# Rescheduling the overflow-block routing and gate computation inside the expert loops of the vector and tensor engines

A Trainium2 kernel in raw Bass, reviewed for correctness before it was run.

## The reference

~~~python
import jax, jax.numpy as jnp
from jax import lax
import numpy as np
D_MODEL = 1024
BATCH = 1
SEQ = 128
DEPTH = 2
DEC_BATCH = 1
DEC_SEQ = 256
PAST_LEN = 128
GRID_W = 64
CHUNK = 128
QBLOCK = 128
WINDOW = 128
ROPE_THETA = 10000.0
EPS = 1e-6
NEG_INF = -1e30
A_WIDTH = 512
A_GROUPS = 4
A_GDIM = A_WIDTH // A_GROUPS
B_HEADS = 8
B_KV_HEADS = 2
B_GROUP = B_HEADS // B_KV_HEADS
B_HEAD_DIM = 64
B_WIDTH = B_HEADS * B_HEAD_DIM
B_SCALE = B_HEAD_DIM ** -0.5
EVEN_IN = 2 * A_WIDTH + B_WIDTH + 2 * B_KV_HEADS * B_HEAD_DIM
EVEN_SPLIT = (A_WIDTH, 2 * A_WIDTH, 2 * A_WIDTH + B_WIDTH, 2 * A_WIDTH + B_WIDTH + B_KV_HEADS * B_HEAD_DIM)
C_HEADS = 16
C_Q_LORA = 384
C_KV_LORA = 256
C_NOPE = 64
C_ROPE = 32
C_QK = C_NOPE + C_ROPE
C_V = 64
C_SCALE = C_QK ** -0.5
ODD_IN = C_Q_LORA + C_KV_LORA + C_ROPE
N_GROUPS = 4
EXPERTS_PER_GROUP = 8
N_EXPERTS = N_GROUPS * EXPERTS_PER_GROUP
TOP_K = 2
D_EXPERT = 256
kernel_name = "hybrid_diffusion_prefix_trunk_step"
f32 = jnp.float32
def rms_norm(x, g):
    xf = x.astype(f32)
    y = xf * lax.rsqrt(jnp.mean(xf * xf, -1, keepdims=True) + EPS)
    return (y * g.astype(f32)).astype(x.dtype)
def layer_norm(x, g):
    xf = x.astype(f32)
    mu = jnp.mean(xf, -1, keepdims=True)
    var = jnp.mean(jnp.square(xf - mu), -1, keepdims=True)
    return ((xf - mu) * lax.rsqrt(var + EPS) * g.astype(f32)).astype(x.dtype)
def adaln(cond, w, b):
    m = jax.nn.silu(cond) @ w + b
    return jnp.split(m[..., None, :], 6, axis=-1)
def axial_angles(n, rot_dim):
    rows_count = n // GRID_W
    rows = jnp.repeat(jnp.arange(rows_count), GRID_W).astype(f32)
    cols = jnp.tile(jnp.arange(GRID_W), rows_count).astype(f32)
    d_axis = rot_dim // 2
    inv = ROPE_THETA ** (-jnp.arange(0, d_axis, 2, dtype=f32) / d_axis)
    ang = jnp.concatenate([rows[:, None] * inv, cols[:, None] * inv], -1)
    return jnp.cos(ang), jnp.sin(ang)
def apply_rope(x, cos, sin):
    xf = x.astype(f32).reshape(x.shape[:-1] + (x.shape[-1] // 2, 2))
    x1, x2 = xf[..., 0], xf[..., 1]
    c, s = cos[:, None, :], sin[:, None, :]
    out = jnp.stack([x1 * c - x2 * s, x1 * s + x2 * c], -1).reshape(x.shape)
    return out.astype(x.dtype)
def softmax_sink(s, sink):
    if sink is None:
        return jax.nn.softmax(s, -1)
    sk = sink.astype(f32)[None, :, :, None, None]
    m = jnp.maximum(jnp.max(s, -1, keepdims=True), sk)
    e = jnp.exp(s - m)
    return e / (jnp.sum(e, -1, keepdims=True) + jnp.exp(sk - m))
def dense_attention(q, k, v, scale, sink):
    bn, nq, kvh, grp, _ = q.shape
    dv = v.shape[-1]
    nb = nq // QBLOCK
    kf, vf = k.astype(f32), v.astype(f32)
    qb = jnp.moveaxis(q.reshape(bn, nb, QBLOCK, kvh, grp, q.shape[-1]), 1, 0)
    def one(qi):
        s = jnp.einsum('bqkgd,bskd->bkgqs', qi.astype(f32), kf) * scale
        p = softmax_sink(s, sink)
        return jnp.einsum('bkgqs,bskd->bqkgd', p, vf).astype(v.dtype)
    o = lax.map(one, qb)
    return jnp.moveaxis(o, 0, 1).reshape(bn, nq, kvh * grp * dv)
def window_attention(q, k, v, kc, vc, scale, sink):
    bn, n, kvh, grp, dh = q.shape
    dv = v.shape[-1]
    nb = n // QBLOCK
    span = QBLOCK + 2 * WINDOW
    pad = ((0, 0), (WINDOW, WINDOW), (0, 0), (0, 0))
    kp = jnp.pad(k, pad).astype(f32)
    vp = jnp.pad(v, pad).astype(f32)
    kcf, vcf = kc.astype(f32), vc.astype(f32)
    qb = jnp.moveaxis(q.reshape(bn, nb, QBLOCK, kvh, grp, dh), 1, 0)
    def one(args):
        qi, start = args
        kw = lax.dynamic_slice_in_dim(kp, start, span, axis=1)
        vw = lax.dynamic_slice_in_dim(vp, start, span, axis=1)
        qpos = start + jnp.arange(QBLOCK)
        kpos = start - WINDOW + jnp.arange(span)
        valid = (jnp.abs(qpos[:, None] - kpos[None, :]) <= WINDOW) & (kpos >= 0) & (kpos < n)
        qf = qi.astype(f32)
        s_loc = jnp.where(valid, jnp.einsum('bqkgd,bskd->bkgqs', qf, kw) * scale, NEG_INF)
        s_ctx = jnp.einsum('bqkgd,bskd->bkgqs', qf, kcf) * scale
        p = softmax_sink(jnp.concatenate([s_loc, s_ctx], -1), sink)
        o = (jnp.einsum('bkgqs,bskd->bqkgd', p[..., :span], vw)
             + jnp.einsum('bkgqs,bskd->bqkgd', p[..., span:], vcf))
        return o.astype(v.dtype)
    o = lax.map(one, (qb, jnp.arange(nb) * QBLOCK))
    return jnp.moveaxis(o, 0, 1).reshape(bn, n, kvh * grp * dv)
def chunk_gmlp(u, v, g_vnorm, w_s, b_s):
    bn, n, _ = u.shape
    u = jax.nn.gelu(u)
    v = layer_norm(jax.nn.gelu(v), g_vnorm)
    vc = v.reshape(bn, n // CHUNK, CHUNK, A_GROUPS, A_GDIM)
    mixed = jnp.einsum('gts,bnsgc->bntgc', w_s, vc) + b_s.T[None, None, :, :, None]
    return u * mixed.reshape(bn, n, A_WIDTH)
def even_mixer(h, p, rope, ctx):
    bn, n, _ = h.shape
    z = h @ p['w_in']
    u, v, q, k, vv = jnp.split(z, EVEN_SPLIT, axis=-1)
    a_out = chunk_gmlp(u, v, p['g_vnorm'], p['w_s'], p['b_s'])
    q = rms_norm(q.reshape(bn, n, B_HEADS, B_HEAD_DIM), p['g_q'])
    k = rms_norm(k.reshape(bn, n, B_KV_HEADS, B_HEAD_DIM), p['g_k'])
    vv = vv.reshape(bn, n, B_KV_HEADS, B_HEAD_DIM)
    sink = p['sink'].reshape(B_KV_HEADS, B_GROUP)
    if ctx is None:
        b_out = dense_attention(q.reshape(bn, n, B_KV_HEADS, B_GROUP, B_HEAD_DIM), k, vv, B_SCALE, sink)
        state = (k, vv)
    else:
        cos, sin = rope
        q = apply_rope(q, cos, sin)
        k = apply_rope(k, cos, sin)
        b_out = window_attention(q.reshape(bn, n, B_KV_HEADS, B_GROUP, B_HEAD_DIM), k, vv,
                                 ctx[0], ctx[1], B_SCALE, sink)
        state = None
    return jnp.concatenate([a_out, b_out], -1) @ p['w_o'], state
def mla_expand(ckv, kpe, w_ukv, g_k):
    bn, n, _ = ckv.shape
    kv = (ckv @ w_ukv).reshape(bn, n, C_HEADS, C_NOPE + C_V)
    k_nope, v = kv[..., :C_NOPE], kv[..., C_NOPE:]
    k = jnp.concatenate([k_nope, jnp.broadcast_to(kpe[:, :, None, :], (bn, n, C_HEADS, C_ROPE))], -1)
    return rms_norm(k, g_k), v
def rope_tail(x, cos, sin):
    return jnp.concatenate([x[..., :C_NOPE], apply_rope(x[..., C_NOPE:], cos, sin)], -1)
def odd_mixer(h, p, rope, ctx):
    bn, n, _ = h.shape
    z = h @ p['w_in']
    cq, ckv, kpe = jnp.split(z, (C_Q_LORA, C_Q_LORA + C_KV_LORA), axis=-1)
    q = (rms_norm(cq, p['g_qa']) @ p['w_uq']).reshape(bn, n, C_HEADS, C_QK)
    q = rms_norm(q, p['g_q'])
    ckv = rms_norm(ckv, p['g_kva'])
    k, v = mla_expand(ckv, kpe, p['w_ukv'], p['g_k'])
    if ctx is None:
        out = dense_attention(q[:, :, :, None, :], k, v, C_SCALE, None)
        state = (ckv, kpe)
    else:
        cos, sin = rope
        q = rope_tail(q, cos, sin)
        k = rope_tail(k, cos, sin)
        kc, vc = mla_expand(ctx[0], ctx[1], p['w_ukv'], p['g_k'])
        out = dense_attention(q[:, :, :, None, :], jnp.concatenate([kc, k], 1),
                              jnp.concatenate([vc, v], 1), C_SCALE, None)
        state = None
    return out @ p['w_o'], state
def hier_moe(h, p):
    bn, n, d = h.shape
    t = h.reshape(-1, d)
    lg = (t @ p['w_rg']).astype(f32) + p['b_rg'].astype(f32)
    pg = jax.nn.softmax(lg, -1)
    _, gsel = lax.top_k(lg, 1)
    gmask = jax.nn.one_hot(gsel[:, 0], N_GROUPS, dtype=f32)
    pg_sel = jnp.sum(pg * gmask, -1)
    le = ((t @ p['w_re']).astype(f32) + p['b_re'].astype(f32)).reshape(-1, N_GROUPS, EXPERTS_PER_GROUP)
    pe = jax.nn.softmax(jnp.einsum('tg,tge->te', gmask, le), -1)
    wk, ik = lax.top_k(pe, TOP_K)
    wk = wk / jnp.sum(wk, -1, keepdims=True)
    w_grp = jnp.sum(jax.nn.one_hot(ik, EXPERTS_PER_GROUP, dtype=f32) * wk[..., None], 1)
    gate = (gmask[:, :, None] * pg_sel[:, None, None] * w_grp[:, None, :]).reshape(-1, N_EXPERTS)
    h1 = jnp.einsum('td,edf->tef', t, p['w1'])
    h3 = jnp.einsum('td,edf->tef', t, p['w3'])
    hh = jax.nn.silu(h1) * h3 * gate[:, :, None].astype(t.dtype)
    return jnp.einsum('tef,efd->td', hh, p['w2']).reshape(bn, n, d)
def trunk_layer(x, cond, p, mixer, rope, ctx):
    sh1, sc1, g1, sh2, sc2, g2 = adaln(cond, p['w_ada'], p['b_ada'])
    h = rms_norm(x, p['g_norm1']) * (1 + sc1) + sh1
    y, state = mixer(h, p, rope, ctx)
    x = x + g1 * y
    h = rms_norm(x, p['g_norm2']) * (1 + sc2) + sh2
    x = x + g2 * hier_moe(h, p)
    return x, state
def setup_inputs(seed: int = 0) -> dict:
    key = jax.random.key(seed)
    ks = iter(jax.random.split(key, 64))
    def nrm(shape, s):
        return jax.random.normal(next(ks), shape, f32) * s
    def gain(n):
        return 1.0 + nrm((n,), 0.1)
    D = D_MODEL
    inp = {}
    inp['x_prompt'] = nrm((BATCH, SEQ, D), 1.0)
    inp['x_sample'] = nrm((DEC_BATCH, DEC_SEQ, D), 1.0)
    inp['cache_l0_k'] = nrm((DEC_BATCH, PAST_LEN, B_KV_HEADS, B_HEAD_DIM), 1.0)
    inp['cache_l0_v'] = nrm((DEC_BATCH, PAST_LEN, B_KV_HEADS, B_HEAD_DIM), 1.0)
    inp['cache_l1_ckv'] = nrm((DEC_BATCH, PAST_LEN, C_KV_LORA), 1.0)
    inp['cache_l1_kpe'] = nrm((DEC_BATCH, PAST_LEN, C_ROPE), 1.0)
    inp['c'] = nrm((DEC_BATCH, D), 1.0)
    inp['c_ctx'] = nrm((D,), 1.0)
    inp['l0_g_norm1'] = gain(D)
    inp['l0_g_norm2'] = gain(D)
    inp['l0_w_ada'] = nrm((D, 6 * D), 0.5 * D ** -0.5)
    inp['l0_b_ada'] = nrm((6 * D,), 0.05)
    inp['l0_w_in'] = nrm((D, EVEN_IN), D ** -0.5)
    inp['l0_g_vnorm'] = gain(A_WIDTH)
    inp['l0_w_s'] = nrm((A_GROUPS, CHUNK, CHUNK), CHUNK ** -0.5)
    inp['l0_b_s'] = 1.0 + nrm((A_GROUPS, CHUNK), 0.1)
    inp['l0_g_q'] = gain(B_HEAD_DIM)
    inp['l0_g_k'] = gain(B_HEAD_DIM)
    inp['l0_sink'] = nrm((B_HEADS,), 0.5)
    inp['l0_w_o'] = nrm((A_WIDTH + B_WIDTH, D), (A_WIDTH + B_WIDTH) ** -0.5)
    inp['l0_w_rg'] = nrm((D, N_GROUPS), D ** -0.5)
    inp['l0_b_rg'] = nrm((N_GROUPS,), 0.01)
    inp['l0_w_re'] = nrm((D, N_EXPERTS), D ** -0.5)
    inp['l0_b_re'] = nrm((N_EXPERTS,), 0.01)
    inp['l0_w1'] = nrm((N_EXPERTS, D, D_EXPERT), D ** -0.5)
    inp['l0_w3'] = nrm((N_EXPERTS, D, D_EXPERT), D ** -0.5)
    inp['l0_w2'] = nrm((N_EXPERTS, D_EXPERT, D), D_EXPERT ** -0.5)
    inp['l1_g_norm1'] = gain(D)
    inp['l1_g_norm2'] = gain(D)
    inp['l1_w_ada'] = nrm((D, 6 * D), 0.5 * D ** -0.5)
    inp['l1_b_ada'] = nrm((6 * D,), 0.05)
    inp['l1_w_in'] = nrm((D, ODD_IN), D ** -0.5)
    inp['l1_g_qa'] = gain(C_Q_LORA)
    inp['l1_w_uq'] = nrm((C_Q_LORA, C_HEADS * C_QK), C_Q_LORA ** -0.5)
    inp['l1_g_kva'] = gain(C_KV_LORA)
    inp['l1_w_ukv'] = nrm((C_KV_LORA, C_HEADS * (C_NOPE + C_V)), C_KV_LORA ** -0.5)
    inp['l1_g_q'] = gain(C_QK)
    inp['l1_g_k'] = gain(C_QK)
    inp['l1_w_o'] = nrm((C_HEADS * C_V, D), (C_HEADS * C_V) ** -0.5)
    inp['l1_w_rg'] = nrm((D, N_GROUPS), D ** -0.5)
    inp['l1_b_rg'] = nrm((N_GROUPS,), 0.01)
    inp['l1_w_re'] = nrm((D, N_EXPERTS), D ** -0.5)
    inp['l1_b_re'] = nrm((N_EXPERTS,), 0.01)
    inp['l1_w1'] = nrm((N_EXPERTS, D, D_EXPERT), D ** -0.5)
    inp['l1_w3'] = nrm((N_EXPERTS, D, D_EXPERT), D ** -0.5)
    inp['l1_w2'] = nrm((N_EXPERTS, D_EXPERT, D), D_EXPERT ** -0.5)
    return inp
def reference(x_prompt, x_sample, cache_l0_k, cache_l0_v, cache_l1_ckv, cache_l1_kpe, c, c_ctx,
              l0_g_norm1, l0_g_norm2, l0_w_ada, l0_b_ada, l0_w_in, l0_g_vnorm, l0_w_s, l0_b_s,
              l0_g_q, l0_g_k, l0_sink, l0_w_o, l0_w_rg, l0_b_rg, l0_w_re, l0_b_re, l0_w1, l0_w3, l0_w2,
              l1_g_norm1, l1_g_norm2, l1_w_ada, l1_b_ada, l1_w_in, l1_g_qa, l1_w_uq, l1_g_kva, l1_w_ukv,
              l1_g_q, l1_g_k, l1_w_o, l1_w_rg, l1_b_rg, l1_w_re, l1_b_re, l1_w1, l1_w3, l1_w2):
    p0 = dict(g_norm1=l0_g_norm1, g_norm2=l0_g_norm2, w_ada=l0_w_ada, b_ada=l0_b_ada, w_in=l0_w_in,
              g_vnorm=l0_g_vnorm, w_s=l0_w_s, b_s=l0_b_s, g_q=l0_g_q, g_k=l0_g_k, sink=l0_sink,
              w_o=l0_w_o, w_rg=l0_w_rg, b_rg=l0_b_rg, w_re=l0_w_re, b_re=l0_b_re,
              w1=l0_w1, w3=l0_w3, w2=l0_w2)
    p1 = dict(g_norm1=l1_g_norm1, g_norm2=l1_g_norm2, w_ada=l1_w_ada, b_ada=l1_b_ada, w_in=l1_w_in,
              g_qa=l1_g_qa, w_uq=l1_w_uq, g_kva=l1_g_kva, w_ukv=l1_w_ukv, g_q=l1_g_q, g_k=l1_g_k,
              w_o=l1_w_o, w_rg=l1_w_rg, b_rg=l1_b_rg, w_re=l1_w_re, b_re=l1_b_re,
              w1=l1_w1, w3=l1_w3, w2=l1_w2)
    params = [p0, p1]
    mixers = [even_mixer, odd_mixer]
    caches = [(cache_l0_k, cache_l0_v), (cache_l1_ckv, cache_l1_kpe)]
    n_lat = x_sample.shape[1]
    ropes = [axial_angles(n_lat, B_HEAD_DIM), axial_angles(n_lat, C_ROPE)]
    y_prompt = x_prompt
    states = []
    for l in range(DEPTH):
        y_prompt, st = trunk_layer(y_prompt, c_ctx, params[l], mixers[l % 2], None, None)
        states.append(st)
    y_sample = x_sample
    for l in range(DEPTH):
        y_sample, _ = trunk_layer(y_sample, c, params[l], mixers[l % 2], ropes[l % 2], caches[l])
    new_l0_k, new_l0_v = states[0]
    new_l1_ckv, new_l1_kpe = states[1]
    return (y_prompt, y_sample, new_l0_k, new_l0_v, new_l1_ckv, new_l1_kpe)
_drawn_inputs = setup_inputs
def setup_inputs(seed=0):
    import zlib
    import numpy as np
    out = dict(_drawn_inputs(seed))
    spreads = {}
    factors = {'cache_l0_k': 4.11,
     'cache_l0_v': 3.186,
     'cache_l1_ckv': 3.452,
     'cache_l1_kpe': 6.626,
     'l0_g_vnorm': 2.789,
     'l0_b_s': 2.99,
     'l0_g_q': 7.854,
     'l0_sink': 64.0,
     'l0_b_rg': 8.0,
     'l0_b_re': 8.0,
     'l1_g_qa': 7.929,
     'l1_g_q': 8.0,
     'l1_g_k': 8.0,
     'l1_b_rg': 49.655,
     'l1_b_re': 32.03}
    for name, (base, spread) in spreads.items():
        noise = np.random.default_rng([zlib.crc32(name.encode()), seed]).standard_normal(out[name].shape)
        drawn = base * np.exp(spread * noise) if base else spread * noise
        out[name] = __import__('jax').numpy.asarray(drawn.astype(out[name].dtype))
    for name, factor in factors.items():
        out[name] = (out[name] * factor).astype(out[name].dtype)
    return out
~~~

## The kernel before

This version passed the check below.

Parts that the change does not touch are left out, as marked.

~~~python
import math
from contextlib import ExitStack
import numpy as np
import concourse.bass as bass
from concourse import mybir
P = 128
D = 1024
KD = D // P
NT = 3
N_LAYERS = 2
EPS = 1e-6
NEG = -1e30
A_WIDTH = 512
A_GROUPS = 4
HD = 64
B_HEADS = 8
QKW = (B_HEADS + 2) * HD
EVEN_IN = 2 * A_WIDTH + QKW + 2 * HD
C_HEADS = 16
HALF = C_HEADS // 2
QK = 96
NOPE = 64
ROPE = 32
Q_LORA = 384
KV_LORA = 256
ODD_IN = Q_LORA + KV_LORA + ROPE
NG = 4
EPG = 8
NE = NG * EPG
DE = 256
SLOTS = 64
MAX_BLOCKS = NT * P // SLOTS
OVER = (2 * NT * P) // (SLOTS + 1)
NB = NE + 1 + OVER
RING = 12
SLOT = 2048
U_ADA = ((0, 12, 24), (32, 40))
U_WIN_UV = 8
U_WIN_QK = 20
U_WO = (48, 153)
U_MOE = (52, 157)
U_WIN1 = 145
U_UQ = 148
U_UKV = 151
S_MOE = (U_MOE[0] % RING, U_MOE[1] % RING)
HEAD = 20
EARLY = (4, 5)
OVER_GROUP = HEAD - len(EARLY)
MOE_UNITS = 3 * (NE + 1 - len(EARLY))
UV = 2 * A_WIDTH
QKV = EVEN_IN - UV
LOOPED = HEAD // 4 - 1
def group(e):
    return e if e < EARLY[0] else e - 2 if e < HEAD else e - 1
def used(unit):
    return unit + 1 if unit < U_MOE[0] else unit + 1 - MOE_UNITS
C_ID, C_TRI, C_SEL, C_MASK, C_R0, C_R1, C_IOTA, C_PRI, C_PRI4 = (
    0, 128, 256, 512, 768, 1024, 1152, 1217, 1249)
C_TOK, C_ROW, C_N = 1253, 1256, 1259
NOWHERE = 2048
RESULT_ROWS = 2 * NT * P
PAIRS = NE // 2
PARAM_COLUMNS = (("gvn", A_WIDTH), ("gqk", QKW), ("bsT", A_GROUPS), ("sink", B_HEADS), ("gkva", KV_LORA),
                 ("gqr", ROPE), ("gkr", ROPE), ("wr", N_LAYERS * KD * (NG + NE)),
                 ("br", N_LAYERS * (NG + NE)))
PARAM_AT = {name: sum(n for _, n in PARAM_COLUMNS[:i]) for i, (name, _) in enumerate(PARAM_COLUMNS)}
PARAM_N = sum(n for _, n in PARAM_COLUMNS)
G1_AT = 2 * KD + N_LAYERS * 48
COLS_N = G1_AT + 7
# ... lines 70 to 126 left out
SEMS = """cond_in x_in con_in late_in rows_in ov_turns_sp ov_turns_pool v_out cache_in ring_full0 ring_full1 ring_full2 ring_full3 ring_full4 ring_full5
# ... lines 128 to 139 left out
def trunk(nc, A, O, Y, M, H, X):
    f32, i32 = mybir.dt.float32, mybir.dt.int32
    ALU, ACT, AX = mybir.AluOpType, mybir.ActivationFunctionType, mybir.AxisListType.X
    ctx = ExitStack()
    with ctx:
        S = {name: ctx.enter_context(nc.semaphore(name)) for name in SEMS}
        ring_full = [S[f"ring_full{i}"] for i in range(RING)]
        def sb(name, *shape, dt=f32):
            return ctx.enter_context(nc.sbuf_tensor(name, [P, *shape], dt))
        ring = sb("ring", RING, SLOT)
        x = sb("x_tiles", NT, D)
        AB = sb("scale_shift", 4 * D)
        G = sb("gate_rows", 2, D)
# ... lines 153 to 166 left out
        W = sb("scratch", 10 * D)
# ... lines 168 to 175 left out
        ps = ctx.enter_context(nc.psum_tensor("psum", [P, 8, 512], f32))
# ... lines 177 to 239 left out
        ysb = view(W, 5376, 2, 512)
        def pair(t, k):
            return view(W, 6144 + (2 * t + k) * D, D) if t < 2 else view(AB, (2 + k) * D, D)
        slotm = view(W, 6400, NT, NB)
        RB = 8704
# ... lines 245 to 263 left out
        H_BANK = ((2, 0, 4), (2, 6, 4))
        LOGITS_BANK = (6, 0)
# ... lines 266 to 272 left out
        MORE_ADA = [range(4 + 2 * n, 6 + 2 * n) if n < 4 else range(8 + n, 9 + n) if n < KD else () for n in range(len(MIX0))]
        ATT1 = [("prompt", q, 0) for q in range(4)] + [("sample", i, t) for i in range(KD) for t in (1, 2)]
        UNITS = [("kv", 3), ("kv", 0), ("q", 0), ("kv", 1), ("q", 1), ("kv", 2), ("q", 2)]
        UNITS = [(kind, t, hb) for kind, t in UNITS for hb in range(2)]
        LAST_KV = max(n for n, u in enumerate(UNITS) if u[0] == "kv")
        C_ORDER = (3, 0, 1, 2)
        KEY_AT = {3: 0, 1: 1, 2: 2, 0: 3}
# ... lines 280 to 299 left out
        def _(sp):
# ... lines 301 to 345 left out
            def load_experts(l):
# ... lines 347 to 376 left out
                for e in range(five + 1, five + 5):
                    for n in range(3):
                        taken(l, group(e) - 4, n)
                        load_expert(l, block_of(e), group(e) % 4, n).then_inc(arrives(group(e) % 4, n), 16)
                with sp.Fori(2, HEAD // 4 - 1) as i:
                    for u in range(4):
                        for n in range(3):
                            sp.wait_ge(S["up_done" if n < 2 else "down_done"], i * 4 + (l * NE + u - 1))
                            load_expert(l, i * 2 + ((u + 2) // 2 + u % 2 * PAIRS), u, n).then_inc(arrives(u, n), 16)
                for e in range(HEAD - 2, HEAD):
                    for n in range(3):
                        taken(l, group(e) - 4, n)
                        load_expert(l, block_of(e), group(e) % 4, n).then_inc(arrives(group(e) % 4, n), 16)
                overflow(l)
                for n in range(3):
                    sp.sem_inc(arrives(OVER_GROUP % 4, n), 16)
                for e in range(HEAD, NE):
                    for n in range(3):
                        taken(l, group(e) - 4, n)
                        load_expert(l, block_of(e), group(e) % 4, n).then_inc(arrives(group(e) % 4, n), 16)
            def overflow(l):
                sp.wait_ge(S["route_ready"], l + 1)
                count = sp.value_load(ovi[0:1, l, 15:16], min_val=0, max_val=OVER)
                sp.wait_ge(S["up_done"], l * NE + HEAD - 3)
                sp.wait_ge(S["down_done"], l * NE + HEAD - 3)
                def one(b):
                    column = bass.ds(b, 1) if not isinstance(b, int) else slice(b, b + 1)
# ... lines 404 to 421 left out
            def load_pairs(l):
                for buf in range(2):
                    sp.wait_ge(S[f"y_out{buf}"], 16 * (l + 1) * PAIRS)
                for t in range(NT):
                    for k in range(2):
                        sp.dma_start(pair(t, k), Y[(k * NT + t) * P:(k * NT + t + 1) * P, :]).then_inc(S[f"pair_rows{t}"], 16)
            sp.dma_start(cols[:, :], A["conditions"]).then_inc(S["cond_in"], 16)
            w_in = A["l0_w_in"].rearrange("(u k p) n -> u p k n", k=2, p=P)
# ... lines 430 to 477 left out
        def _(pe):
# ... lines 479 to 604 left out
            def transpose_rows(buf):
                for half in range(2):
                    for k in range(KD // 2):
                        at = (half * (KD // 2) + k) * P
                        last = nc.tensor.transpose(ps[:, half, k * P:(k + 1) * P], xg[:, buf, at:at + P], ident)
                    last.then_inc(S["gathered"], 1)
            def overflow_tokens():
                for t in range(NT):
                    last = nc.tensor.matmul(ps[0:SLOTS, 7, 8:10], rows_over[:, t, :], ov_numbers[:, t, :],
                                            start=t == 0, stop=t == NT - 1)
                return last
            def transpose_overflow():
                for k in range(KD):
                    last = nc.tensor.transpose(ps[:, k // 4, k % 4 * P:(k % 4 + 1) * P], xg_over[:, k * P:(k + 1) * P], ident)
                return last
            def up(par, mine, w1, w3):
                for k in range(KD):
                    for n, w in enumerate((w1, w3)):
                        last = nc.tensor.matmul(ps[64 * n:64 * n + 64, 2 + par, 0:DE], mine[:, k, :],
                                                part(w, k * DE, DE), start=k == 0, stop=k == KD - 1)
                return last
            def transpose_hh():
                for k in range(2):
                    last = nc.tensor.transpose(ps[:, 4, k * P:(k + 1) * P], hh[:, k * P:(k + 1) * P], ident)
                return last
            def down(par, w2):
                for k in range(2):
                    for n in range(2):
                        last = nc.tensor.matmul(ps[64 * n:64 * n + 64, 5 + par, :], hhT[:, par, k, :],
                                                part(w2, k * D + n * 512, 512),
                                                start=k == 0, stop=k == 1)
                return last
            def experts(l):
                base = l * NE
                def slot(g, n):
                    return (S_MOE[l] + 3 * g + n) % RING
                def matrix(g, n):
                    return early[g[0]][n] if isinstance(g, tuple) else ring[:, slot(g, n), :]
                def filled(g, n, i):
                    if isinstance(g, tuple):
                        if g[0] == EARLY[0]:
                            pe.wait_ge(S["early_in"], 48 * (l + 1))
                        else:
                            pe.wait_ge(S["early2_in"], 64 * (l + 1))
                    else:
                        pe.wait_ge(ring_full[slot(g, n)], i * 16 + 16 * ((U_MOE[l] + 3 * g + n) // RING + 1))
                def step(e, u, g, i, pair=None, ahead=True):
                    par = u % 2
                    pe.wait_ge(S["xT_ready"], e + (base + 2 - par))
                    for n in range(2):
                        filled(g, n, i)
                    up(par, xT[:, u // 2, :, par * SLOTS:(par + 1) * SLOTS], matrix(g, 0), matrix(g, 1)).then_inc(S["up_done"], 1)
                    if not ahead:
                        return
                    if par == 0:
                        pe.wait_ge(S["rows_ready"], pair + (l * PAIRS + 3))
                        slot_tokens(u // 2)
                    else:
                        buf = (u + 1) // 2 % 2
                        pe.wait_ge(S[f"xg_in{buf}"], pair * 8 + 16 * l * (7 + buf) + (16 if u == 1 else 8))
                        transpose_rows(buf)
                def down_step(e, u, g, i):
                    pe.wait_ge(S["hhT_ready"], e + (base + 1))
                    filled(g, 2, i)
                    pe.wait_ge(S["y_evac"], e + (base + 1))
                    down(u % 2, matrix(g, 2)).then_inc(S["down_done"], 1)
                def rest(e):
                    pe.wait_ge(S["hh_ready"], e + (base + 1))
                    transpose_hh().then_inc(S["hhT_in_psum"], 1)
                def place(e):
                    return e % 4, (e,) if e in EARLY else group(e) % 4, group(e) // 4
                pe.wait_ge(S["rows_ready"], l * PAIRS + 1)
                gather(0)
                pe.wait_ge(S["rows_ready"], l * PAIRS + 2)
                slot_tokens(0)
                slot_tokens(1)
                gather(1)
                step(0, *place(0), pair=0)
                rest(0)
                for e in range(1, EARLY[1] + 2):
                    step(e, *place(e), pair=e // 2)
                    down_step(e - 1, *place(e - 1))
                    rest(e)
                with pe.Fori(1, LOOPED) as i:
                    for u in range(4):
                        e = i * 4 + (u + 3)
                        step(e, (u + 3) % 4, (u + 1) % 4, i + (u + 1) // 4, pair=i * 2 + (u + 3) // 2)
                        down_step(i * 4 + (u + 2), (u + 2) % 4, u, i)
                        rest(e)
                for e in range(4 * LOOPED + 3, HEAD):
                    step(e, *place(e), pair=e // 2)
                    if e == HEAD - 1:
                        pe.wait_ge(S[f"ov_dve_steps{l}"], 1)
                        overflow_tokens().then_inc(S[f"ov_pe_steps{l}"], 1)
                    down_step(e - 1, *place(e - 1))
                    rest(e)
                down_step(HEAD - 1, *place(HEAD - 1))
                overflow(l)
                for e in range(HEAD, NE):
                    step(e, *place(e), pair=e // 2, ahead=e + (4 if e % 2 == 0 else 1) < NE)
                    if e > HEAD:
                        down_step(e - 1, *place(e - 1))
                    rest(e)
                down_step(NE - 1, *place(NE - 1))
            def over_matrix(l, n):
                return ring[:, (S_MOE[l] + 3 * (OVER_GROUP % 4) + n) % RING, :]
            def overflow(l):
                pe.wait_ge(S["route_ready"], l + 1)
                count = pe.value_load(ovi[0:1, l, 15:16], min_val=0, max_val=OVER)
                pe.wait_ge(S[f"ov_dve_steps{l}"], 2)
                def one(b):
                    if not isinstance(b, int):
                        pe.wait_ge(S[f"ov_dve_steps{l}"], b * 4 + 1)
                        overflow_tokens().then_inc(S[f"ov_pe_steps{l}"], 1)
                    pe.wait_ge(S[f"ov_x{l}"], b * 16 + 16)
                    transpose_overflow().then_inc(S[f"ov_pe_steps{l}"], 1)
                    pe.wait_ge(S[f"ov_dve_steps{l}"], b * 4 + 3)
                    pe.wait_ge(S[f"ov_w{l}"], b * 48 + 48)
                    up(0, xT_over, over_matrix(l, 0), over_matrix(l, 1)).then_inc(S[f"ov_pe_steps{l}"], 1)
                    pe.wait_ge(S[f"ov_dve_steps{l}"], b * 4 + 4)
                    transpose_hh().then_inc(S[f"ov_pe_steps{l}"], 1)
                    pe.wait_ge(S[f"ov_act_steps{l}"], b * 3 + 2)
                    down(0, over_matrix(l, 2)).then_inc(S[f"ov_pe_steps{l}"], 1)
                with pe.If(count > 0):
                    one(0)
                pe.end_ifs()
                with pe.If(count > 1):
                    with pe.Fori(1, OVER) as b:
                        with pe.If(b < count):
                            one(b)
                        pe.end_ifs()
                pe.end_ifs()
            def router(l):
                def logits(t):
                    wait_hT(2 * l + 1, t + 1)
                    for k in range(KD):
                        last = nc.tensor.matmul(ps[:, LOGITS_BANK[l], t * 36:(t + 1) * 36], h2T[:, t % 2, k, :],
                                                wr[:, l, k, :], start=k == 0, stop=k == KD - 1)
                    last.then_inc(S["logits_in_psum"], 1)
                logits(0)
                logits(1)
                transpose_h(2 * l + 1, hp, 2)
                logits(2)
                if l == 0:
                    transpose_modulation(1, 5)
                pe.wait_ge(S["picks_ready"], l + 1)
                nc.tensor.matmul(ps[:, 7, 0:4 * NE], con[:, C_TRI:C_TRI + P], picks, start=True, stop=False)
                for s in range(NT):
                    last = nc.tensor.matmul(ps[:, 7, (s + 1) * NE:4 * NE], ones[:, :], picks[:, 0:(NT - s) * NE],
                                            start=False, stop=s == NT - 1)
                last.then_inc(S["rank_in_psum"], 1)
            for n in range(KD // 2):
                ada_unit(0, n)
            pe.wait_ge(S["con_in"], 16)
            for t in range(NT):
                transpose_h(0, h3, t)
            for n in range(KD // 2, KD):
                ada_unit(0, n)
            transpose_modulation(0, 7)
            def modulated(k):
                pe.wait_ge(S["mod_dve"], k // 2 + 1)
                if k % 2:
                    pe.wait_ge(S["mod_act"], k // 2 + 1)
            def mix(t):
                if t == 0:
                    pe.wait_ge(S["kc_ready"], 1)
                pe.wait_ge(S["v_ready"], t + 1)
                if t:
                    pe.wait_ge(S["a_ready"], t)
                for g in range(A_GROUPS):
                    last = nc.tensor.matmul(ps[:, 6, g * P:(g + 1) * P], wsT[:, g, :],
                                            va[:, t, g * P:(g + 1) * P], start=True, stop=True)
                last.then_inc(S["mixed_in_psum"], 1)
            def project0(first, width, columns, signal):
                for k in range(KD):
                    if first == U_WIN_QK and k in (3, 5, 7):
                        mix(k // 2 - 1)
                    unit = first + k // 2
                    arrived(unit)
                    if first == U_WIN_UV:
                        modulated(k)
                    for t in range(NT):
                        for n, (c0, c1) in enumerate(columns):
                            at = k % 2 * width
                            last = nc.tensor.matmul(ps[:, 2 * t + n, 0:c1 - c0], hT[:, t, k, :],
# ... lines 790 to 1029 left out
        def _(act):
# ... lines 1031 to 1109 left out
            def experts(l):
# ... lines 1111 to 1127 left out
                for u in range(4):
                    gate(u + 1, u + 1)
                    take_out(u, u, 0)
                    evac_hh(u + 1, u + 1)
                with act.Fori(1, LOOPED) as i:
                    for u in range(4):
                        e = i * 4 + (u + 1)
                        gate(e, u + 1)
                        take_out(i * 4 + u, u, i)
                        evac_hh(e, u + 1)
                for e in range(4 * LOOPED + 1, NE):
                    gate(e, e)
                    if e != HEAD:
                        take_out(e - 1, (e - 1) % 4, (e - 1) // 4)
                    evac_hh(e, e)
                    if e == HEAD - 1:
                        take_out(e, e % 4, e // 4)
                        overflow(l)
# ... lines 1146 to 1167 left out
            def scale_pair(l, t):
                act.wait_ge(S[f"pair_rows{t}"], 32 * (l + 1))
                nc.scalar.activation(pair(t, 0), pair(t, 0), ACT.Identity, scale=gates[:, t, 0:1]).then_inc(S["pair_scaled"], 1)
            def router(l):
                act.wait_ge(S["gexp_in"], l + 1)
# ... lines 1173 to 1362 left out
        def _(dve):
            V = nc.vector
# ... lines 1365 to 1491 left out
            def first_max(src, first, key, top, mask, n):
# ... lines 1493 to 1496 left out
                link(V.tensor_tensor(mask, key, over(ss[:, 60:63], 2, [P, NT, n]), ALU.is_equal))
            def one_hot_block(b, done):
                block = slice(b, b + 1) if isinstance(b, int) else bass.ds(b, 1)
                column = slice(NE + b, NE + b + 1) if isinstance(b, int) else bass.ds(b + NE, 1)
# ... lines 1501 to 1524 left out
            RANK_AT = at[0]
# ... lines 1526 to 1565 left out
            def route_blocks(l):
# ... lines 1567 to 1570 left out
                link(V.tensor_copy(blk, jumps))
                for n in range(2, MAX_BLOCKS):
                    V.scalar_tensor_tensor(out=nover, in0=cnt, scalar=float(SLOTS * n), in1=nover,
                                           op0=ALU.is_gt, op1=ALU.add)
                    link(V.scalar_tensor_tensor(out=jumps, in0=rank, scalar=float(SLOTS * n), in1=jumps,
                                                op0=ALU.is_ge, op1=ALU.add))
                V.scalar_tensor_tensor(out=mod, in0=jumps, scalar=-float(SLOTS), in1=rank, op0=ALU.mult, op1=ALU.add)
                link(V.tensor_copy(scan[0][:, 16:], nover))
                for n in range(5):
                    src = scan[n % 2]
                    link(V.tensor_tensor(scan[(n + 1) % 2][:, 16:], src[:, 16:], src[:, 16 - 2 ** n:16 + NE - 2 ** n], ALU.add))
                link(V.tensor_tensor(ofs, scan[1][:, 16:], nover, ALU.subtract))
            def route_tokens(l):
                link(V.scalar_tensor_tensor(out=first_row, in0=ofs, scalar=-1.0, in1=pri, op0=ALU.add, op1=ALU.add))
                link(V.tensor_tensor(blk, blk, over(first_row, 1, [P, NT, NE]), ALU.mult))
                link(V.tensor_tensor(blk, blk, jumps, ALU.add))
                link(V.tensor_tensor(blk, blk, over(iota[:, 0:NE], 1, [P, NT, NE]), ALU.add))
                for k in range(2):
                    V.tensor_tensor(key, pick2[k], blk, ALU.mult)
                    link(V.tensor_tensor(le, pick2[k], mod, ALU.mult))
                    V.tensor_reduce(blks[:, k, :], key, AX, ALU.add)
                    link(V.tensor_reduce(mods[:, k, :], le, AX, ALU.add))
                link(V.tensor_scalar(mods, mods, 1.0, None, ALU.add))
            def route_overflow(l):
                for k in range(2):
                    dst = slotm[:, :, NE:] if k == 0 else hit
                    link(V.tensor_tensor(dst, over(iota[:, NE:NB], 1, [P, NT, OVER + 1]),
                                         over(blks[:, k, :], 2, [P, NT, OVER + 1]), ALU.is_equal))
                    if k:
                        link(V.scalar_tensor_tensor(out=ov_row_numbers, in0=hit, scalar=float(RESULT_ROWS),
                                                    in1=over(con[:, C_ROW:C_ROW + NT], 2, [P, NT, OVER + 1]),
                                                    op0=ALU.mult, op1=ALU.add))
                    link(V.tensor_tensor(dst, dst, over(mods[:, k, :], 2, [P, NT, OVER + 1]), ALU.mult))
                link(V.tensor_tensor(slotm[:, :, NE:], slotm[:, :, NE:], hit, ALU.add))
                o1, n1 = ofs[0:1, :], scan[1][0:1, 16:]
                bi = over(iota[0:1, 0:OVER], 2, [1, OVER, NE])
                V.tensor_tensor(obs[0:1], over(o1, 1, [1, OVER, NE]), bi, ALU.is_le)
                link(V.tensor_tensor(obs2[0:1], over(n1, 1, [1, OVER, NE]), bi, ALU.is_gt))
                link(V.tensor_tensor(obs[0:1], obs[0:1], obs2[0:1], ALU.mult))
                link(V.tensor_tensor(obs[0:1], obs[0:1], over(iota[0:1, 0:NE], 1, [1, OVER, NE]), ALU.mult))
                link(V.tensor_reduce(obe[0:1], obs[0:1], AX, ALU.add))
                link(V.tensor_copy(ovi[0:1, l, 0:OVER], obe[0:1]))
                V.tensor_copy(ovi[0:1, l, 15:16], n1[:, NE - 1:NE]).then_inc(S["route_ready"], 1)
            def route_gates(l):
                dve.wait_ge(S["gexp_out"], l + 1)
                link(V.tensor_reduce(pg, gexp, AX, ALU.add))
                dve.wait_ge(S["eexp_out"], l + 1)
                V.reciprocal(pg, pg)
                link(V.tensor_scalar(wk[:, :, 0], e21, 1.0, None, ALU.add))
                link(V.reciprocal(wk[:, :, 0], wk[:, :, 0]))
                link(V.tensor_tensor(wk[:, :, 1], e21, wk[:, :, 0], ALU.mult))
                link(V.tensor_tensor(gates[:, :, :], wk, over(pg, 2, [P, NT, 2]), ALU.mult))
            def experts(l):
                base = l * NE
                def take_rows(half, buf, count):
                    dve.wait_ge(S["gathered"], count)
                    part = slice(half * (KD // 2), (half + 1) * (KD // 2))
                    V.tensor_copy(xT[:, buf, part, :], ps[:, half, :].rearrange("p (k s) -> p k s", s=P))\
                        .then_inc(S["xT_ready"], 1)
                def take_tokens(j, buf):
                    dve.wait_ge(S["idx_in_psum"], l * PAIRS + 2 if isinstance(j, int) and j < 2 else j + (l * PAIRS + 1))
                    for h in range(2):
                        block = j + h * PAIRS
                        block = slice(block, block + 1) if isinstance(j, int) else bass.ds(block, 1)
                        found = ps[h * SLOTS:(h + 1) * SLOTS, 7, 4 * buf + h:4 * buf + h + 1]
                        for n in range(2):
                            V.tensor_scalar(rowi[n * SLOTS:(n + 1) * SLOTS, block], found, float(NOWHERE + n), None, ALU.add)
                    column = slice(j, j + 1) if isinstance(j, int) else bass.ds(j, 1)
                    V.tensor_scalar(toki[:, column], ps[:, 7, 4 * buf + 2:4 * buf + 3], float(NOWHERE), None, ALU.add)\
                        .then_inc(S["idx_ready"], 1)
                def product(e, u):
                    dve.wait_ge(S["silu_ready"], e + (base + 1))
                    V.tensor_tensor(hh[64:128, :], silu, ps[64:128, 2 + u % 2, 0:DE], ALU.mult)\
                        .then_inc(S["hh_ready"], 1)
                def ahead(e, j, u):
                    if u % 2 == 0:
                        take_tokens(j + 2, u // 2)
                        one_hot(j + 3, (u // 2 + 1) % 2)
                    else:
                        for half in range(2):
                            take_rows(half, (u // 2 + 1) % 2, e + (base + 2 + half))
                link(V.memset(hh[0:64, :], 0.0))
                take_rows(0, 0, base + 1)
                take_tokens(0, 0)
                take_tokens(1, 1)
                take_rows(1, 0, base + 2)
                one_hot(2, 0)
                route_blocks(l)
                product(0, 0)
                ahead(0, 0, 0)
                route_tokens(l)
                product(1, 1)
                ahead(1, 0, 1)
                route_overflow(l)
                product(2, 2)
                ahead(2, 1, 2)
                route_gates(l)
                product(3, 3)
                ahead(3, 1, 3)
                with dve.Fori(1, LOOPED) as i:
                    for u in range(4):
                        product(i * 4 + u, u)
                        ahead(i * 4 + u, i * 2 + u // 2, u)
                for e in range(4 * LOOPED, NE):
                    if e == HEAD:
                        overflow(l)
                    product(e, e % 4)
                    j = e // 2
                    if e % 2 == 0:
                        if j + 2 < PAIRS:
                            take_tokens(j + 2, j % 2)
                        if j + 3 < PAIRS:
                            one_hot(j + 3, (j + 1) % 2)
                    elif j + 1 < PAIRS:
                        for half in range(2):
                            take_rows(half, (j + 1) % 2, e + (base + 2 + half))
                    if e == HEAD - 2:
                        one_hot_block(0, S[f"ov_dve_steps{l}"])
                    if e == HEAD - 1:
                        overflow_rows(l, 0)
            def overflow_rows(l, b):
                dve.wait_ge(S[f"ov_pe_steps{l}"], b * 5 + 1)
                for n in range(2):
                    V.tensor_scalar(ov_rows[n * SLOTS:(n + 1) * SLOTS, 1:2], ps[0:SLOTS, 7, 9:10], float(NOWHERE + n), None, ALU.add)
                V.tensor_scalar(ov_rows[0:SLOTS, 0:1], ps[0:SLOTS, 7, 8:9], float(NOWHERE), None, ALU.add)\
                    .then_inc(S[f"ov_dve_steps{l}"], 1)
            def overflow(l):
                dve.wait_ge(S["route_ready"], l + 1)
                count = dve.value_load(ovi[0:1, l, 15:16], min_val=0, max_val=OVER)
                dve.wait_ge(S["xT_ready"], l * NE + HEAD + 2)
                def one(b):
                    if not isinstance(b, int):
                        one_hot_block(b, S[f"ov_dve_steps{l}"])
                        overflow_rows(l, b)
                    dve.wait_ge(S[f"ov_pe_steps{l}"], b * 5 + 2)
                    for half in range(2):
                        last = V.tensor_copy(xT_over[:, half * 4:half * 4 + 4, :],
                                             ps[:, half, :].rearrange("p (k s) -> p k s", s=P)[:, :, 0:SLOTS])
                    last.then_inc(S[f"ov_dve_steps{l}"], 1)
                    dve.wait_ge(S[f"ov_act_steps{l}"], b * 3 + 1)
                    V.tensor_tensor(hh[64:128, :], silu, ps[64:128, 2, 0:DE], ALU.mult).then_inc(S[f"ov_dve_steps{l}"], 1)
                    dve.wait_ge(S[f"ov_pe_steps{l}"], b * 5 + 5)
                    dve.sem_inc(S[f"ov_free{l}"], 1)
                with dve.If(count > 0):
                    one(0)
                dve.end_ifs()
                with dve.If(count > 1):
                    with dve.Fori(1, OVER) as b:
                        with dve.If(b < count):
                            dve.wait_ge(S[f"ov_out{l}"], b * 16)
                            one(b)
                        dve.end_ifs()
                dve.end_ifs()
                dve.sem_inc(S["ov_passed"], 1)
            def combine(l, t):
                dve.wait_ge(S[f"pair_rows{t}"], 32 * (l + 1))
                p0, p1 = pair(t, 0), pair(t, 1)
                dve.wait_ge(S["pair_scaled"], 3 * l + t + 1)
                link(V.scalar_tensor_tensor(out=p0, in0=p1, scalar=gates[:, t, 1:2], in1=p0,
                                            op0=ALU.mult, op1=ALU.add))
                dve.wait_ge(S["g2_in"], 32 * (l + 1))
                link(V.tensor_tensor(p0, p0, G[:, cond_of(t), :], ALU.mult))
                dve.wait_ge(S["x_back"], 48 * (l + 1))
                V.tensor_tensor(x[:, t, :], x[:, t, :], p0, ALU.add).then_inc(S["x_updated"], 1)
                dve.wait_ge(S["x_updated"], 6 * l + 4 + t)
            V.memset(scT[:, :, :], 0.0)
            V.memset(eps[:, :], EPS)
            V.memset(ones[:, :], 1.0).then_inc(S["tiles_cleared"], 1)
            def mixed():
                for t in range(NT):
                    dve.wait_ge(S["mixed_in_psum"], t + 1)
                    for g in range(A_GROUPS):
                        part = slice(g * P, (g + 1) * P)
                        last = V.scalar_tensor_tensor(out=cat0[:, t, part], in0=ps[:, 6, part],
                                                      scalar=bsT[:, g:g + 1], in1=ua[:, t, part],
                                                      op0=ALU.add, op1=ALU.mult)
                    last.then_inc(S["a_ready"], 1)
            for t in range(NT):
                norm(0, t)
            for t in range(NT):
                evac_h(0, hT, t)
            dve.wait_ge(S["hT_act"], NT)
            modulation(0, 0)
            modulation_columns(0, 7)
            dve.wait_ge(S["mod_ready"], 1)
            for k in range(0, KD, 2):
                V.tensor_scalar(hT[:, 0, k, :], hT[:, 0, k, :], scale(0, 0, k), shift(0, 0, k), ALU.mult, ALU.add)
                V.tensor_scalar(hT[:, 1:3, k, :], hT[:, 1:3, k, :], scale(0, 1, k), shift(0, 1, k), ALU.mult, ALU.add)\
                    .then_inc(S["mod_dve"], 1)
            dve.wait_ge(S["late_in"], LATE * 16)
            for t in range(NT):
                dve.wait_ge(S["v_in"], t + 1)
                link(V.bn_stats(ss[:, 40:46], va[:, t, :]))
                link(V.bn_aggr(ss[:, 46 + 2 * t:48 + 2 * t], ss[:, 40:46]))
            V.tensor_copy(ss[:, 32:35], ss[:, 47:53:2]).then_inc(S["var_ready"], 1)
            dve.wait_ge(S["var_roots"], 1)
            link(V.reciprocal(ss[:, 60:63], ss[:, 36:39]))
            for t in range(NT):
                v = va[:, t, :]
                link(V.tensor_scalar(v, v, ss[:, 46 + 2 * t:47 + 2 * t], ss[:, 60 + t:61 + t],
                                     ALU.subtract, ALU.mult))
                V.tensor_tensor(v, v, gvn[:, :], ALU.mult).then_inc(S["v_ready"], 1)
            modulation(0, 1)
            mixed()
            for t in range(NT):
                if t == 2:
                    modulation(0, 2)
                dve.wait_ge(S["z_act_done"], t + 1)
                V.tensor_reduce(ss[:, 8:18], sq0.rearrange("p (h d) -> p h d", h=B_HEADS + 2), AX, ALU.add)\
                    .then_inc(S["sums_ready"], 1)
                dve.wait_ge(S["roots_ready"], t + 1)
# ... lines 1782 to 2027 left out
        def _(pool):
# ... lines 2029 to 2050 left out
            def fetch_overflow(l, b):
                pool.wait_ge(S[f"ov_dve_steps{l}"], b * 4 + 2)
                pool.sem_inc(S["ov_turns_pool"], 1)
                pool.indirect_dma_start(xg_over[0:SLOTS, :], None, H[l], bass.IndirectOffsetOnAxis(ov_rows[0:SLOTS, 0:1], 0),
# ... lines 2055 to 2077 left out
            for l in range(N_LAYERS):
# ... lines 2079 to 2101 left out
                for e in range(NE):
                    if e % 2 == 0 and e // 2 + 2 < PAIRS:
                        fetch_tokens(l, e // 2 + 2)
                    if e == HEAD - 2:
                        fetch_overflow(l, 0)
                    put_rows(l, e)
                    if e == HEAD - 1:
                        overflow(l)
                    if e == 2 * EARLY[0]:
# ... lines 2111 to 2115 left out
LATE = 4
_PACKED = ("c", "c_ctx", "l0_g_vnorm", "l0_g_q", "l0_g_k", "l0_b_s", "l0_sink", "l1_g_qa", "l1_g_kva", "l1_g_q", "l1_g_k",
           *(f"l{l}_{n}" for l in range(N_LAYERS) for n in ("g_norm1", "g_norm2", "b_ada", "w_rg", "b_rg", "w_re", "b_re")))
_OUTS = [(1, P, D), (1, 2 * P, D), (1, P, 2, HD), (1, P, 2, HD), (1, P, KV_LORA), (1, P, ROPE)]
def kernel(**inputs):
# ... lines 2121 to 2129 left out
    A = {k[3:]: nc.dram_tensor(k, v.shape, mybir.dt.from_np(v.dtype), kind="ExternalInput").ap()
         for k, v in arrays.items()}
    O = [nc.dram_tensor(f"out_{i}", s, mybir.dt.float32, kind="ExternalOutput").ap() for i, s in enumerate(_OUTS)]
    Y = nc.dram_tensor("expert_rows", (RESULT_ROWS, D), mybir.dt.float32).ap()
    M = nc.dram_tensor("gate_rows_hbm", (N_LAYERS, 2, P, 512), mybir.dt.float32).ap()
    H = [nc.dram_tensor(f"token_rows_hbm{l}", (NT * P, D), mybir.dt.float32).ap() for l in range(N_LAYERS)]
    X = [nc.dram_tensor(f"token_state_hbm{l}", (NT * P, D), mybir.dt.float32).ap() for l in range(N_LAYERS)]
# ... lines 2137 to 2140 left out
~~~

## The change

The change takes three routing stages (`route_tokens`, `route_overflow`, `route_gates`) out of the first expert steps on the Vector engine, where they delay the start of the expert pipeline. They now run in the unrolled tail, at e = 16, 17 and 20, before their results are needed. The first overflow block's one-hot is built at e = 17 and its row numbers are taken at e = 18. On the tensor engine `overflow_tokens` moves ahead of `step(19)`, so that the overflow rows can be fetched one expert earlier.

~~~diff
--- before.py
+++ after.py
@@ -691,12 +691,12 @@
                         step(e, (u + 3) % 4, (u + 1) % 4, i + (u + 1) // 4, pair=i * 2 + (u + 3) // 2)
                         down_step(i * 4 + (u + 2), (u + 2) % 4, u, i)
                         rest(e)
                 for e in range(4 * LOOPED + 3, HEAD):
-                    step(e, *place(e), pair=e // 2)
                     if e == HEAD - 1:
                         pe.wait_ge(S[f"ov_dve_steps{l}"], 1)
                         overflow_tokens().then_inc(S[f"ov_pe_steps{l}"], 1)
+                    step(e, *place(e), pair=e // 2)
                     down_step(e - 1, *place(e - 1))
                     rest(e)
                 down_step(HEAD - 1, *place(HEAD - 1))
                 overflow(l)
@@ -1657,15 +1657,12 @@
                 one_hot(2, 0)
                 route_blocks(l)
                 product(0, 0)
                 ahead(0, 0, 0)
-                route_tokens(l)
                 product(1, 1)
                 ahead(1, 0, 1)
-                route_overflow(l)
                 product(2, 2)
                 ahead(2, 1, 2)
-                route_gates(l)
                 product(3, 3)
                 ahead(3, 1, 3)
                 with dve.Fori(1, LOOPED) as i:
                     for u in range(4):
@@ -1683,12 +1680,17 @@
                             one_hot(j + 3, (j + 1) % 2)
                     elif j + 1 < PAIRS:
                         for half in range(2):
                             take_rows(half, (j + 1) % 2, e + (base + 2 + half))
+                    if e == 4 * LOOPED:
+                        route_tokens(l)
+                    if e == HEAD - 3:
+                        route_overflow(l)
+                        one_hot_block(0, S[f"ov_dve_steps{l}"])
                     if e == HEAD - 2:
-                        one_hot_block(0, S[f"ov_dve_steps{l}"])
-                    if e == HEAD - 1:
                         overflow_rows(l, 0)
+                    if e == HEAD:
+                        route_gates(l)
             def overflow_rows(l, b):
                 dve.wait_ge(S[f"ov_pe_steps{l}"], b * 5 + 1)
                 for n in range(2):
                     V.tensor_scalar(ov_rows[n * SLOTS:(n + 1) * SLOTS, 1:2], ps[0:SLOTS, 7, 9:10], float(NOWHERE + n), None, ALU.add)
~~~

## The check

The check is the build for the chip, then a run in the instruction-level simulator with its race detector on. The run must end, and the outputs must be finite and agree with the reference within bounds. The ways it can end:

A. it passes
B. a data race: two accesses to the same memory (SBUF, PSUM or DRAM) that nothing orders, a PSUM bank conflict among them
C. a semaphore race: a wait that different increments can meet, or an increment or clear that is not ordered with a wait and can change what the wait sees
D. deadlock or hang: instructions wait on each other for ever, whether the build finds the cycle, the simulator stops, or the run times out
E. NaN or inf turns up in an output or on the way
F. wrong values: finite, but they differ from the reference by more than the check allows
G. a read of memory that was never written or still holds another tile's data, or an access out of bounds
H. the build refuses the kernel: no space, an operand or instruction that the hardware rules do not allow, or a check of the builder such as low-precision accumulation
I. the chip stops the program with an error

## The review, before the run

Constants: HEAD = 20, LOOPED = 4, OVER = 11, NB = 44. The PE loop covers e = 7..18, and its tail `range(4 * LOOPED + 3, HEAD)` is e = 19 alone. The DVE tail starts at e = 16.

**PSUM bank 7 (highest risk).** PE writes it in `slot_tokens` and in `overflow_tokens` (`ps[0:SLOTS, 7, 8:10]`). DVE reads it in `take_tokens` (columns `4 * buf` to `4 * buf + 2`) and in `overflow_rows` (columns 8 and 9).

- Ordinary steps are ordered for the whole bank. `step` waits `rows_ready >= pair + (l * PAIRS + 3)`, and the `one_hot` behind that count follows every earlier `take_tokens` on DVE.
- The first two `take_tokens` wait for `l * PAIRS + 2`, so both `slot_tokens` are finished. For `take_tokens(0, 0)` column-level safety would need only the first, so this code orders by bank.
- Before the change, `one_hot_block(0, ...)` ran at e = 18 after `take_tokens(11, 1)`. Its increment of `ov_dve_steps` to 1 told PE that this read of bank 7 was over.
- After the change that increment comes at e = 17, before `product(18)` and `take_tokens(11, 1)`.

What PE holds before the moved `overflow_tokens`, for l = 0:
- `step(18)`: `xT_ready >= 20` and `rows_ready >= 12`, the latter from `one_hot(11)` at e = 16.
- `down_step(17)`: `hhT_ready` and `y_evac`, both for earlier work.
- `rest(18)`: `hh_ready >= 19`, which is `product(18)`.
- `ov_dve_steps >= 1`, from e = 17.

None of these follows `take_tokens(11, 1)`, which DVE issues after `product(18)`. Its `idx_ready` reaches PE only later, for example through Pool's fetch and the `xg_in1` wait of `step(21)`. The later `ov_pe_steps` wait in `overflow_rows` orders only what DVE does afterwards.

So PE writes columns 8:10 on partitions 0:64 while DVE may read columns 4, 5 and 6 of the same bank, across the same quadrants. The bytes differ, but the Trainium skill's "PSUM — Partial Sum Buffer" page says a TensorE write and a VectorE access to one bank and quadrant collide even at disjoint columns. The fp32 `down(17)` probably lets DVE finish first in practice, but that is timing and not an order.

**overflow_rows against later PE writes.** Safe. PE's `overflow(l)` waits `ov_dve_steps >= 2` before `step(20)` can reach `slot_tokens`.

**Deadlock.** DVE at e = 18 waits `ov_pe_steps >= 1`. PE needs only `product(18)` and the e = 17 increment to supply it. Pool at e = 18 waits `ov_dve_steps >= 2`, by which time `put_rows(17)` is already behind it. SP waits for `route_ready` only after loading experts 18 and 19, and DVE raises it at e = 17. No cycle is found.

**Counts.** `ov_dve_steps` still goes 1 (one-hot), 2 (rows), 3, 4. `ov_pe_steps` still starts with `overflow_tokens`. `xT_ready` reaches `l * NE + 22` by e = 19, matching DVE's wait in `overflow`. `route_ready` still rises once per layer.

**Route data.** `route_blocks` still precedes the loop, and the stages keep their relative order. `slotm[:, :, NE:]` and `ov_row_numbers` are linked before `one_hot_block` reads them. `gates` is written at e = 20, before `product(21)`. It therefore precedes the last `y_out`, `load_pairs` and `scale_pair`.

**Scratch lifetime.** `blk`, `mod`, `gexp` and `e21` now stay live across the loop, and the gate inputs also across the overflow block. Their views and the `xg_over`/`xT_over` placement are not shown, so an alias is possible. Nothing visible shows one.

**Numerics and build.** The arithmetic, operands and shapes are unchanged.

Least trusted: the moved `overflow_tokens` behind a `wait_ge(ov_dve_steps, 1)` that no longer covers `take_tokens(11, 1)`.

A 0.14, B 0.75, C 0.02, D 0.03, E 0.01, F 0.03, G 0.01, H 0.01, I 0.00

Forecast: B

## The result

The version failed with a data race.

~~~text
PsumBankConflict: PSUM bank conflict (core 0): PE WRITE(psum) and the earlier DVE READ(psum) both use PSUM bank 7, partitions 0-31, and nothing orders them: the earlier instruction is DVE instruction #423 and engine PE is only synchronized with DVE instructions through #418. Two engines may not access one 2048-byte PSUM bank within the same 32-partition quadrant at the same time, reads included and whether or not their bytes overlap (here partitions 0-127 on DVE and 0-63 on PE): the bank is one single-ported RAM per partition and the hardware does not arbitrate. On trn2 the NEFF runs to completion and NRT reports TRAINIUM_NC_ERROR_TYPE_PSUM_COLLISION (NRT_EXEC_COMPLETED_WITH_ERR, code 1004), a colliding read can return corrupted data and a colliding Activation or DVE write is mostly dropped; measured for every pairing of a PE write, an Activation read or write and a DVE read or write in one block, clean across quadrants and across banks. Order the two with a semaphore wait, or put them on different banks. (neuron-cc's scheduler fences such pairs, in a pass concourse does not run; Tile serializes the accesses to each PSUM bank.)
Prior Instruction I-6588 : DVE TensorScalarPtr out=[dt.int32@slot_tokens_set+11:[[16, 128], [1, 1]]] in=[dt.float32@psum_set+3590:[[4096, 128], [1, 1]], 2048] op0=AluOpType.add reverse0=False op1=AluOpType.bypass reverse1=False apply_transpose=False is_tensor_scalar_addr=False is_scalar_tensor_tensor=False is_tensor_tensor_scan=False negate_second_output=False  update:S[idx_ready]++1
Current Instruction I-2072 :  PE Matmult wait:S[ov_dve_steps0]>=1 out=[dt.float32@psum_set+3592:[[4096, 64], [1, 2]]] in=[dt.float32@scratch_set+10234:[[10240, 128], [1, 2]], dt.float32@scale_shift_set+2560:[[4096, 128], [1, 64]]] start_tensor_calc=True stop_tensor_calc=False tile_size=(128, 64) tile_position=(0, 0) 
~~~

## The repair

A later version passed the same check. Against the failing version:

~~~diff
--- before.py
+++ after.py
@@ -687,18 +687,19 @@
                     rest(e)
                 with pe.Fori(1, LOOPED) as i:
                     for u in range(4):
                         e = i * 4 + (u + 3)
                         step(e, (u + 3) % 4, (u + 1) % 4, i + (u + 1) // 4, pair=i * 2 + (u + 3) // 2)
                         down_step(i * 4 + (u + 2), (u + 2) % 4, u, i)
                         rest(e)
                 for e in range(4 * LOOPED + 3, HEAD):
                     if e == HEAD - 1:
+                        pe.wait_ge(S["idx_ready"], l * PAIRS + HEAD // 2 + 2)
                         pe.wait_ge(S[f"ov_dve_steps{l}"], 1)
                         overflow_tokens().then_inc(S[f"ov_pe_steps{l}"], 1)
                     step(e, *place(e), pair=e // 2)
                     down_step(e - 1, *place(e - 1))
                     rest(e)
                 down_step(HEAD - 1, *place(HEAD - 1))
                 overflow(l)
                 for e in range(HEAD, NE):
                     step(e, *place(e), pair=e // 2, ahead=e + (4 if e % 2 == 0 else 1) < NE)
@@ -706,18 +707,19 @@
                         down_step(e - 1, *place(e - 1))
                     rest(e)
                 down_step(NE - 1, *place(NE - 1))
             def over_matrix(l, n):
                 return ring[:, (S_MOE[l] + 3 * (OVER_GROUP % 4) + n) % RING, :]
             def overflow(l):
                 pe.wait_ge(S["route_ready"], l + 1)
                 count = pe.value_load(ovi[0:1, l, 15:16], min_val=0, max_val=OVER)
                 pe.wait_ge(S[f"ov_dve_steps{l}"], 2)
+                pe.wait_ge(S["xT_ready"], l * NE + HEAD + 2)
                 def one(b):
                     if not isinstance(b, int):
                         pe.wait_ge(S[f"ov_dve_steps{l}"], b * 4 + 1)
                         overflow_tokens().then_inc(S[f"ov_pe_steps{l}"], 1)
                     pe.wait_ge(S[f"ov_x{l}"], b * 16 + 16)
                     transpose_overflow().then_inc(S[f"ov_pe_steps{l}"], 1)
                     pe.wait_ge(S[f"ov_dve_steps{l}"], b * 4 + 3)
                     pe.wait_ge(S[f"ov_w{l}"], b * 48 + 48)
                     up(0, xT_over, over_matrix(l, 0), over_matrix(l, 1)).then_inc(S[f"ov_pe_steps{l}"], 1)
~~~

## Which parts matter

Each of these was run through the same check:

- only the part of the repair at lines 696 to 696 (from `pe.wait_ge(S[f"ov_dve_steps{l}"], 1)`) of the failing version: failed with a data race, as before
- only the part of the repair at lines 715 to 715 (from `def one(b):`) of the failing version: failed with a data race, as before

## Why

The race comes from moving `one_hot_block(0, S[f"ov_dve_steps{l}"])` on the Vector engine from e = 18 to e = 17. That call raises `ov_dve_steps` to 1. At e = 18 it stood after `take_tokens(j + 2, j % 2)`, so the tensor engine's `pe.wait_ge(S[f"ov_dve_steps{l}"], 1)` also proved that this read of PSUM bank 7 had finished. At e = 17 the same count proves nothing about e = 18.

The message names the pair.
- The DVE read is at psum element 3590, which is 7 * 512 + 6: bank 7, column `4 * buf + 2` with buf = 1. It writes column 11 of its output and raises `idx_ready`, so it is the last instruction of `take_tokens(11, 1)`. The loop ends at `take_tokens(9, ...)`, so j = 11 belongs to e = 18 of the tail.
- The PE write is at 3592, bank 7 column 8, 64 partitions by 2. It is the t = 0 matmul of `overflow_tokens()` in layer 0.

Before that matmul, PE's newest evidence about DVE is `rest(18)`, which waits `hh_ready` >= 19, raised by `product(18)`. `take_tokens(11, 1)` follows it with four `tensor_scalar` and one more into `toki`. If `product(18)` is #418, those five are #419 to #423, which fits "only synchronized with DVE instructions through #418" exactly.

The swap on PE is not the root. `step(19)` waits `xT_ready` >= 20, raised at e = 17, and an `xg_in0` count that visibly belongs to an earlier pair. With `overflow_tokens()` left after `step(19)` the pair would still look unordered (not run).

The repair's first line, `pe.wait_ge(S["idx_ready"], l * PAIRS + HEAD // 2 + 2)`, asks for 12 in layer 0. `idx_ready` rises once per `take_tokens`, and j = 11 is the twelfth, so PE waits for the very read the tool reported. This is a true order.

The second line, `pe.wait_ge(S["xT_ready"], l * NE + HEAD + 2)` in PE's `overflow`, closes a second hole made by the same change. `overflow_rows` went from e = 19 to e = 18. Formerly `ov_dve_steps` >= 2 came after the `take_rows` of e = 19, which read banks 0 and 1. `transpose_overflow()` writes those same banks. After the move, PE can pass `ov_dve_steps` >= 2 and `ov_x{l}` while those reads are pending. `hh_ready` >= 20 in `rest(19)` covers only `product(19)`, which precedes them. `xT_ready` >= 22 is raised by the second `take_rows` of e = 19 (2 at the start plus 2 for each of ten odd experts).

The part runs decide that both lines are needed: each alone still fails with a data race. Their messages are not printed. That the run with only line 696 stops at banks 0 and 1 is inferred from the code. The run with only line 715 presumably repeats the printed message, since `overflow_tokens()` comes earlier.

The moves of `route_tokens`, `route_overflow` and `route_gates` are left alone by the repair, and that version passes, so their new places break nothing the check sees.

## On a chip

Both pairs could do harm if they overlap: the Trainium skill's "PSUM — Partial Sum Buffer" page says a TensorE write and a VectorE read in one bank and quadrant raise a collision error even at disjoint columns, and that colliding reads mostly get wrong data. Here that read fills `toki`, and in the second pair `transpose_overflow()` would overwrite the very bytes `take_rows` copies. Whether they overlap in time on a chip is not shown.

## The review in hindsight

The forecast B was right, with the right pair. The deciding step was listing what PE holds before the moved matmul and closing each item: "`rest(18)`: `hh_ready >= 19`, which is `product(18)`", then finding that none follows `take_tokens(11, 1)`. Treating the order as a matter of bank and not bytes completed it.

It missed the second unordered pair. "**overflow_rows against later PE writes.** Safe." follows only bank 7. The old `ov_dve_steps` >= 2 also covered the `take_rows` of e = 19, because `overflow_rows(l, 0)` stood below it under `if e == HEAD - 1`. Asking what PE does first after that wait leads to `transpose_overflow()` and banks 0 and 1. The line "`xT_ready` reaches `l * NE + 22` by e = 19, matching DVE's wait in `overflow`" checked DVE's wait. PE's `overflow` had no such wait.

The remark that "`down(17)` probably lets DVE finish first in practice" also overlooked that `route_overflow` now runs on DVE between the e = 17 work and `product(18)`. If DVE is late, PE waits in `rest(18)`, after `down(17)`, and then needs only two transposes before the write.

## What to carry to other kernels

When an instruction that raises a semaphore moves earlier in its engine's stream, list every access it jumps over: each one loses the order that waiters drew from that count, though the count itself still adds up. Do this for every increment moved, and for every PSUM bank or SBUF buffer the waiter touches next, not only the one first thought of. Restore the order with a wait on the semaphore raised by the jumped access itself, at the count that access brings it to, as both lines of this repair do.
